# A change to a kernel

A Trainium2 kernel in raw Bass. Each change is traced through the code before it is run; then its result is given, and at the end why.

## The inputs

From the reference program:

~~~python
D_MODEL = 2048
BATCH = 1
SEQ = 256
DEPTH = 1
CHUNK = 64
D_MIX = D_MODEL
NORM_EPS = 1e-6
DSA_WIDTH = D_MIX // 2
DSA_HEAD_DIM = 128
DSA_HEADS = DSA_WIDTH // DSA_HEAD_DIM
IDX_HEADS = 16
IDX_DIM = 64
TOPK_MAX = 256
ROPE_THETA = 10000.0
RWKV_WIDTH = D_MIX - DSA_WIDTH
RWKV_HEAD_DIM = 64
RWKV_HEADS = RWKV_WIDTH // RWKV_HEAD_DIM
DECAY_LORA = 64
AICL_LORA = 64
GATE_LORA = 160
GN_EPS = 64e-5
N_GROUPS = 4
EXPERTS_PER_GROUP = 4
N_EXPERTS = N_GROUPS * EXPERTS_PER_GROUP
TOP_K_IN_GROUP = 2
D_EXPERT = 512
DSA_SPLITS = (DSA_WIDTH, DSA_WIDTH, DSA_WIDTH, IDX_HEADS * IDX_DIM, IDX_DIM, IDX_HEADS)
RWKV_SPLITS = (RWKV_WIDTH, DECAY_LORA, RWKV_WIDTH, RWKV_WIDTH, AICL_LORA, GATE_LORA)
DSA_COLS = sum(DSA_SPLITS)
RWKV_COLS = sum(RWKV_SPLITS)
IN_COLS = DSA_COLS + RWKV_COLS
A_HEADS = 8
A_EXPAND = 128
A_HEAD_V = 128
A_WIDTH = A_HEADS * A_EXPAND
A_CHUNK = 16
B_GROUPS = ((128, 1), (512, 4), (2048, 16))
B_HEADS_PER_GROUP = 4
B_HEAD_DIM = 64
C_WIDTH = 768
def setup_inputs(seed=0):
    out = dict(first_inputs(seed))
    for name, value in second_inputs(seed + 1).items():
        if name != "x":
            out[name + "_2"] = value
    return out
def setup_inputs(seed=0):
    import zlib
    import numpy as np
    out = dict(_drawn_inputs(seed))
    spreads = {}
    factors = {'q_gain': 7.277,
     'k_gain': 8.0,
     'k_k': 22.336,
     'k_a': 3.0,
     'ln_x_w': 6.824,
     'ln_x_b': 26.91,
     'b_route_group': 8.0,
     'b_route_expert': 29.315,
     'rel_bias_2': 49.662,
     'mix_norm_pre_2': 5.194,
     'mix_norm_post_2': 86.251,
     'b_gate_2': 37.926,
     'hgrn_norm_w_2': 53.989,
     'conv_b_2': 64.0,
     'conv_ln_g_2': 200.0,
     'conv_ln_b_2': 200.0,
     'mlp_norm_pre_2': 21.656,
     'mlp_norm_post_2': 88.651,
     'g_ffn': 4.797}
    for name, (base, spread) in spreads.items():
        noise = np.random.default_rng([zlib.crc32(name.encode()), seed]).standard_normal(out[name].shape)
        drawn = base * np.exp(spread * noise) if base else spread * noise
        out[name] = __import__('jax').numpy.asarray(drawn.astype(out[name].dtype))
    for name, factor in factors.items():
        out[name] = (out[name] * factor).astype(out[name].dtype)
    return out
~~~

## The kernel

This version passes the check below. Parts that the changes do not touch are left out, as marked.

~~~python
from contextlib import ExitStack
import numpy as np
import concourse.bass as bass
from concourse import mybir
F32 = mybir.dt.float32
F32R = mybir.dt.float32r
U32 = mybir.dt.uint32
ALU = mybir.AluOpType
ACT = mybir.ActivationFunctionType
AX = mybir.AxisListType
P = 128
D = 2048
S = 256
T = S // P
KT = D // P
RING = 8
FEW = 4
KC = 4
NB = 512
# ... lines 20 to 30 left out
NG, EPG = 4, 4
NE = NG * EPG
FE = 512
SLICES = 16
GH, GK = 8, 128
GW = GH * GK
# ... lines 37 to 75 left out
def rotary(width):
# ... lines 77 to 79 left out
    both = np.stack([np.cos(ang.astype(np.float64)), np.sin(ang.astype(np.float64))])
# ... lines 81 to 104 left out
def over(ap, axis, n):
    a = ap.unsqueeze(axis)
    shape = list(a.shape)
    shape[axis] = n
    return a.broadcast_to(shape)
class Steps:
    def __init__(self, engine, sem):
        self.engine, self.sem, self.n = engine, sem, 0
# ... lines 113 to 117 left out
class Ring:
    def __init__(self, nc, sem, buf):
        self.buf = buf
        self.full = [sem(f"slot{i}_full") for i in range(RING)]
        self.free = [sem(f"slot{i}_free") for i in range(RING)]
        self.loads, self.uses = [0] * RING, [0] * RING
# ... lines 124 to 130 left out
    def first(self, sp, src, slots=RING, begin=0, view=None):
# ... lines 132 to 135 left out
    def rest(self, sp, src, iters, body, slots=RING):
        per, base = body // slots, [n - 1 for n in self.loads]
# ... lines 138 to 142 left out
        for j in range(slots, body):
            ap = src(iters - 1, j)
            self.load(sp, j % slots, ap, base[j % slots] + (iters - 1) * per + j // slots + 1, ap.shape[-1])
        for n in range(slots):
            self.loads[n] = base[n] + iters * per
    def done(self, engine, j, i, body, slots=RING):
        engine.wait_ge(self.free[j % slots], i * (body // slots) + (self.uses[j % slots] + j // slots + 2))
    def used(self, iters, body, slots=RING):
        for n in range(slots):
# ... lines 152 to 163 stand in the diff
        tt = slice(t * P, (t + 1) * P)
        return self.a[0][:, k, tt], self.a[1][:, k, tt]
    def begin_scalar(self, sc, cols=lambda j: NB):
        for q in range(4):
            ks = slice(q * KC, (q + 1) * KC)
            self.nc.scalar.copy(self.a[0][:, ks], self.act[:, ks]).then_inc(self.act_hi, 1)
            if q < 2:
                self.hi(sc, q, 0, cols(q))
# ... lines 172 to 189 left out
    def chunks(self, make, engine, i, first, last, cols=lambda j: NB):
# ... lines 191 to 200 left out
    def hi_half(self, sc, j, half, i, cols=NB):
        ring, slot = self.ring, j % self.slots
        if half == 0:
            sc.wait_ge(ring.full[slot], i * (16 * (self.body // self.slots)) + 16 * (ring.uses[slot] + j // self.slots + 1))
# ... lines 205 to 208 left out
        self.nc.scalar.copy(self.w[0][:, self._half(j, half), :, 0:cols],
                            self.view[:, slot, ks, 0:cols]).then_inc(self.hi_done, 1)
    def hi(self, sc, j, i, cols=NB):
        for half in range(2):
            self.hi_half(sc, j, half, i, cols)
# ... lines 214 to 218 left out
    def lo(self, ve, j, i, cols=NB):
        for half in range(2):
            self.lo_half(ve, j, half, i, cols)
    def use_half(self, pe, j, half, out, parts, k0, first, last, cols=NB, tiles=T, i=0):
# ... lines 223 to 232 left out
        mm.then_inc(self.half_used if half == 0 else self.ring.free[j % self.slots], 1)
    def use(self, pe, j, i, out, parts, k0, first, last, cols=NB, tiles=T):
        if not self.ready:
            pe.wait_ge(self.act_lo, k0 // KC + 1)
        for half in range(2):
            self.use_half(pe, j, half, out, parts, k0, first and half == 0, last and half == 1, cols, tiles, i)
# ... lines 239 to 255 left out
class Chip:
    def __init__(self, nc, ctx, dram):
        self.nc, self.dram = nc, dram
        self.psum = ctx.enter_context(nc.psum_tensor("psum", [P, 8, 512], F32))
        self.const = ctx.enter_context(nc.sbuf_tensor("const", [P, MAIN], F32))
        self.ring = Ring(nc, lambda n: ctx.enter_context(nc.semaphore(n)),
                         ctx.enter_context(nc.sbuf_tensor("ring", [P, RING, KC, NB], F32)))
        self.cols = ctx.enter_context(nc.sbuf_tensor("cols", [P, P], F32))
        self.warm = ctx.enter_context(nc.sbuf_tensor("warm", [P, 1], F32))
    def c(self, name):
        at, n = COL[name]
# ... lines 267 to 269 left out
class Stage:
    def __init__(self, chip, name):
        self.chip, self.name, self.ctx, self.sems = chip, name, ExitStack(), []
    def __enter__(self):
        return self
    def __exit__(self, *error):
        if error[0] is None:
            for sem in self.sems:
# ... lines 278 to 285 stand in the diff
    def steps(self, engine, name):
        return Steps(engine, self.sem(name))
CC = {}
_n = 0
for _k, _r in (("g_mix", KT), ("g_ffn", KT), ("mix_norm_pre_2", KT), ("mlp_norm_pre_2", KT), ("c_2", KT),
# ... lines 291 to 295 left out
    nc, ring, d = chip.nc, chip.ring, chip.dram
# ... lines 297 to 333 left out
class Normed:
    def __init__(self, chip, st, x, y, sums, out, gain, shift=None):
        self.chip, self.x, self.y, self.sums, self.out, self.gain, self.shift = chip, x, y, sums, out, gain, shift
        self.mean, self.rs, self.tmp = (st.sb(f"n_{n}", [P, T]) for n in ("mean", "rs", "tmp"))
        self.dve, self.asked, self.rooted, self.scaled, self.turned, self.left, self.left2 = (
            st.sem(f"n_{n}") for n in ("dve", "asked", "rooted", "scaled", "turned", "left", "left2"))
        self.groups = KT // 2
# ... lines 341 to 350 left out
        at = slice(q * NB, (q + 1) * NB)
# ... lines 352 to 395 left out
class Modulation:
    def __init__(self, chip, ctx):
        nc = chip.nc
        self.chip, self.used, self.loaded, self.left, self.start = chip, 0, 0, 0, 0
        self.row = ctx.enter_context(nc.sbuf_tensor("ada_row", [P, NB], F32))
        self.copied, self.stored = (ctx.enter_context(nc.semaphore(f"ada_{n}")) for n in ("copied", "stored"))
        at = CC["c_2"][0]
        self.c = lambda k: chip.cols[:, at + k:at + k + 1].broadcast_to([P, 32])
        self.bank = lambda part: chip.psum[:, 7]
    def source(self, i, j):
        part, k = divmod(self.loaded + j, KT)
        w = self.chip.dram["w_ada_2"][0]
        return w[k * P:(k + 1) * P, part * D:(part + 1) * D].rearrange("p (b n) -> p b n", n=NB)
    SPARE = 48
    def spares(self, st, tiles, conditioned):
        self.tiles, self.conditioned = tiles, conditioned
# ... lines 412 to 414 left out
    def spare_sync(self, sp):
        for j in range(self.SPARE):
# ... lines 417 to 419 left out
            sp.dma_start(self.tiles[j % 2], self.source(0, j)).then_inc(self.filled[j % 2], 16)
# ... lines 421 to 434 left out
    def spare_scalar(self, sc):
        for part in range(self.SPARE // KT):
            yield self.spare_tick(part * KT + KT - 1) + 1
            sc.wait_ge(self.spent, part * KT + KT)
# ... lines 439 to 442 left out
        ring = self.chip.ring
# ... lines 444 to 446 left out
        ring, n = self.chip.ring, (upto - self.start) // RING
        ring.loads, ring.uses = [x + n - 1 for x in self.loads], [x + n for x in self.uses]
# ... lines 449 to 452 left out
    def use(self, pe, n):
        ring, nc = self.chip.ring, self.chip.nc
        for j in range(self.used, self.used + n):
            part, k = divmod(j, KT)
            if k == 0 and part:
                pe.wait_ge(self.copied, part)
            pe.wait_ge(ring.full[j % RING], 16 * (self.uses[j % RING] + (j - self.start) // RING + 1))
            self.product(pe, j, ring.buf[:, j % RING]).then_inc(ring.free[j % RING], 1)
        self.used += n
# ... lines 462 to 467 left out
    def leave(self, sc):
        last = self.left * KT + KT - 1
        sc.wait_ge(self.chip.ring.free[last % RING], self.uses[last % RING] + (last - self.start) // RING + 2)
# ... lines 471 to 482 left out
def rwkv(chip, mixT, x1, vt, bonus, ada):
    nc, d, bank = chip.nc, chip.dram, chip.psum
# ... lines 485 to 494 left out
    with Stage(chip, "rw") as st:
# ... lines 496 to 512 left out
        low = pool_[:, 10240:10240 + 4 * S].rearrange("p (j s) -> p j s", j=4)
# ... lines 514 to 540 left out
        at = lambda r0, a, n: d["proj1"][r0:r0 + S, DSA_COLS + a:DSA_COLS + a + n].rearrange("(t p) n -> p t n", p=P)
        mu_of = lambda a, n: row(d["rwkv_shift_mix"][:, a:a + n])
        with nc.Block() as block:
# ... lines 544 to 583 left out
            def _(ve):
# ... lines 585 to 638 left out
                wide = lambda n, m: over(over(mask(n), 1, m), 1, 2)
# ... lines 640 to 937 left out
ORDER_OUT = [(0, 0), (0, 1), (1, 0), (1, 1), (0, 2), (0, 3), (1, 2), (1, 3)] + [(b, c) for b in (2, 3) for c in range(KC)]
def mix_output(chip, mixT, x1, vt, bonus, ada, weights, next_weights):
    nc, d, ring, bank = chip.nc, chip.dram, chip.ring, chip.psum
    body, turns_at, spare = len(ORDER_OUT), 3, 8
# ... lines 942 to 946 left out
    last = lambda b: max(j for j, at in enumerate(ORDER_OUT) if at[0] == b)
    spare_slot = lambda n: FEW + n % FEW
    ada.end(72)
    with Stage(chip, "wout") as st:
        split = Split(st, ring, mixT, body, slots=FEW)
        lnr = st.sb("lnr", [P, 2, AW])
        norm, stat, newton = (st.sb(n, [P, T, RH]) for n in ("norm", "stat", "newton"))
        x_in, left, rows_in, dve, centred, squared, asked, rooted, ready, turned, moved = (
            st.sem(n) for n in ("x_in", "left", "rows_in", "dve", "centred", "squared", "asked", "rooted", "ready",
                                "turned", "moved"))
        with nc.Block() as block:
# ... lines 958 to 977 left out
            def _(pe):
                def turn_rows():
                    pe.wait_ge(ready, 1)
# ... lines 981 to 1003 left out
            def _(sc):
                hi = lambda first, end: split.chunks(split.hi, sc, 0, first, end)
# ... lines 1006 to 1025 left out
            def _(ve):
# ... lines 1027 to 1056 left out
                nc.vector.tensor_tensor(sq, y, gate, ALU.mult).then_inc(ready, 1)
# ... lines 1058 to 1060 left out
                for j in range(5, body + 2):
                    if j < body:
                        lo(j, j + 1)
                    if j - 2 in [last(b) for b in range(D // NB)]:
                        if j - 2 == last(0):
                            ve.wait_ge(x_in, 16)
                        leave(ORDER_OUT[j - 2][0])
        ring.used(1, body, FEW)
        for s in range(FEW, RING):
            ring.uses[s] += spare // FEW
# ... lines 1071 to 1076 stand in the diff
    def __init__(self, chip, st):
        self.d = chip.dram
        self.w, self.b = st.sb("w", [P, KT, NG + NE]), st.sb("b", [P, NG + NE])
        self.masks = st.sb("masks", [P, NCONST - RT0])
        self.w_in, self.b_in, self.masks_in = (st.sem(n) for n in ("w_in", "b_in", "masks_in"))
# ... lines 1082 to 1088 left out
def normed_parts(chip, name, x, y, parts, gain, ada, inputs):
    nc, bank = chip.nc, chip.psum
    with Stage(chip, name) as st:
# ... lines 1092 to 1096 left out
        with nc.Block() as block:
# ... lines 1098 to 1126 left out
            def _(pe):
                ada.use(pe, 8)
                pe.wait_ge(scaled, T)
                for g in range(groups):
# ... lines 1131 to 1133 left out
                        k, t = 2 * g + q // T, q % T
                        mm = nc.tensor.transpose(bank[:, g % 4, q * P:(q + 1) * P], y[:, t, k * P:(k + 1) * P],
                                                 chip.c("ident"))
# ... lines 1137 to 1160 stand in the diff
    N = NG + NE
    with Stage(chip, "route") as st:
        w, b, masks, w_in, b_in, masks_in = inputs.w, inputs.b, inputs.masks, inputs.w_in, inputs.b_in, inputs.masks_in
        w_parts = [st.sb(f"w_{n}", [P, KT, N], F32R) for n in ("hi", "lo")]
# ... lines 1165 to 1168 left out
        sel, ep, emax = st.sb("sel", [P, T, EPG]), st.sb("ep", [P, T, EPG]), st.sb("emax", [P, T])
        big, kept, share = st.sb("big", [P, T, 8]), st.sb("kept", [P, T, 8]), st.sb("share", [P, T])
        tmp = st.sb("tmp", [P, T, NG, EPG])
        size, rank, of = st.sb("size", [P, NG]), st.sb("rank", [P, NG]), st.sb("of", [P, NG, NG])
        place, mine, where = st.sb("place", [P, T]), st.sb("mine", [P, T]), st.sb("where", [P, T, NG])
        ahead, orders = st.sb("ahead", [P, T, NG]), st.sb("orders", [P, NG])
        slots = st.sb("slots", [P, T, SLOTS], F32R)
        exact = slots[:].bitcast(F32)
        y_hi, y_lo = (st.sb(f"y_{n}", [P, T, D], F32R) for n in ("hi", "lo"))
# ... lines 1178 to 1188 left out
        with nc.Block() as block:
# ... lines 1190 to 1261 left out
            def _(ve):
# ... lines 1263 to 1338 left out
                for k in range(KT):
                    ve.wait_ge(hi_made, k + 1)
                    for src in (slice(AT[BOTH], SLOTS), slice(0, AT[BOTH])):
                        at = slice(LOW[BOTH], LOW[1]) if src.start else slice(LOW[1], T * SLOTS)
                        ins = nc.vector.scalar_tensor_tensor(rt.slot_parts[:, k, at], gather(k)[:, src], gain[:, k:k + 1],
                                                             rt.slot_parts[:, k, src].bitcast(F32), ALU.mult,
# ... lines 1345 to 1347 left out
                for r in range(1, NG):
                    n, at = CAP[r], (r - 1) * S
                    step(nc.vector.tensor_copy(back[0:n, r - 1], bank[0:n, 3 + at // 512, at % 512:at % 512 + S]))
# ... lines 1351 to 1358 stand in the diff
    last = len(ROUNDS) - 1
    body = len(ROUNDS) * one
    base = lambda s: n_up + s * one
    rank = lambda s: ROUNDS[s][0]
    tiles = lambda s: T if rank(s) == 0 else 1
    rows = lambda s: P if rank(s) == 0 else CAP[rank(s)]
    both = lambda s: rank(s) == BOTH
    wide = lambda s: T * rows(s) if both(s) else rows(s)
    half = CAP[BOTH]
# ... lines 1368 to 1375 stand in the diff
            st.sem(n) for n in ("mod_in", "mod_dve", "mod_turned", "mod_made", "squared"))
        act_done, he_done, turned, heT_hi, heT_lo, added, placed, returned = (
            st.sem(n) for n in ("act_done", "he_done", "turned", "heT_hi", "heT_lo", "added", "placed", "returned"))
        below, gated, upped = (st.sem(n) for n in ("below", "gated", "upped"))
        def parts(s):
            if rank(s) == 0:
                return split.parts
            at, low_at = (slice(x[rank(s)], x[rank(s)] + wide(s)) for x in (AT, LOW))
            if both(s):
                return lambda k, t: (rt.slot_parts[:, k, at], None)
            return lambda k, t: (rt.slot_parts[:, k, at], rt.slot_parts[:, k, low_at])
        def he_parts(s):
            if both(s):
                return lambda k, t: (heT[0][:, k, 0:wide(s)], None)
            return lambda k, t: tuple(x[:, k, t * P:t * P + rows(s)] for x in heT)
        flat = lambda k: bank[:, 4 + k].rearrange("p (k s) -> p k s", k=2)
        one_tile = bank[:, 4].rearrange("p (k s) -> p k s", k=KC)
        with nc.Block() as block:
            @block.sync
            def _(sp):
                chunk = expert_chunk(sp, rt, source)
                sp.wait_ge(ada.stored, 16 * 6)
                sp.dma_start(mod_rows, d["mod"][0:1].rearrange("a (r p) -> (a r) p", p=P)).then_inc(mod_in, 16)
                sp.dma_start(mod_bias, d["b_ada_2"].rearrange("a (r p) -> (a r) p", p=P)).then_inc(mod_in, 16)
                ring.rest(sp, chunk, 1, body)
# ... lines 1401 to 1425 stand in the diff
                    for k in range(KC):
                        for t in range(tiles(s)):
                            at = (k % 2 * T + t if rank(s) == 0 else k) * P
                            mm = nc.tensor.transpose(bank[:, 4 + (k // 2 if rank(s) == 0 else 0), at:at + n],
                                                     he[0:n, t, k * P:(k + 1) * P], chip.c("ident")[0:n, 0:n])
                    mm.then_inc(turned, 1)
                def give_back(s, b, low_bank):
                    r, n = rank(s), wide(s)
                    if b == 0:
                        pe.wait_ge(added, 4 * s + 4)
                        pe.wait_ge(heT_lo, s + 2)
                    if b > 1:
                        pe.wait_ge(returned, 4 * (r - 1) + b - 1)
                    for t in range(T):
                        mm = nc.tensor.matmul(bank[:, low_bank + b % 2 * 2 + t], back[0:n, r - 1, t * P:(t + 1) * P],
# ... lines 1441 to 1461 stand in the diff
                def f(s, j):
                    n = rows(s)
                    ring.done(sc, j, 0, body)
                    if both(s):
                        nc.scalar.copy(he[0:half, 1], bank[half:2 * half, 0]).then_inc(below, 1)
                        return
                    nc.scalar.activation(he[0:n, 0:tiles(s)], bank[0:n, 0:tiles(s)], ACT.Silu).then_inc(act_done, 1)
                def gated_silu(s):
                    sc.wait_ge(gated, ROUNDS[s][1] + 1)
                    nc.scalar.activation(he[0:half, 0], he[0:half, 0], ACT.Silu).then_inc(act_done, 1)
                def below_up(s, j):
                    ring.done(sc, j, 0, body)
                    nc.scalar.copy(he[0:half, 1], bank[half:2 * half, 2]).then_inc(below, 1)
                def turned_hi(s):
                    sc.wait_ge(turned, s + 1)
                    if rank(s) == 0:
                        for k in range(2):
                            ins = nc.scalar.copy(heT[0][:, 2 * k:2 * k + 2], flat(k))
                    else:
                        ins = nc.scalar.copy(heT[0][:, :, 0:rows(s)], one_tile[:, :, 0:rows(s)])
                    ins.then_inc(heT_hi, 1)
                hi(0, 0, 6)
                f(0, 3)
# ... lines 1485 to 1500 stand in the diff
                for b in range(4):
                    sc.wait_ge(returned, 4 * (rank(last - 1) - 1) + b + 1)
# ... lines 1503 to 1508 left out
            def _(ve):
# ... lines 1510 to 1530 left out
                def turned_lo(s):
# ... lines 1532 to 1541 left out
                    ins.then_inc(heT_lo, 1)
                def add(s, b, j):
                    n, cols = wide(s), slice(b * NB, (b + 1) * NB)
                    ring.done(ve, j, 0, body)
                    if rank(s) == 0:
                        if 0 < s < last and ends(s - 1):
                            ve.wait_ge(returned, 4 * (rank(s - 1) - 1) + b + 1)
                        ins = nc.vector.tensor_tensor(x1[:, :, cols], x1[:, :, cols], bank[:, low(s, b):low(s, b) + 2],
                                                      ALU.add)
                    elif ROUNDS[s][1] == 0:
                        ins = nc.vector.tensor_copy(sums[0:n, cols], bank[0:n, low(s, b)])
                    else:
                        ve.wait_ge(added, 4 * s)
                        ins = nc.vector.tensor_tensor(sums[0:n, cols], sums[0:n, cols], bank[0:n, low(s, b)], ALU.add)
                    ins.then_inc(added, 1)
                def give_back(s, b, low_bank):
                    cols, at = slice(b * NB, (b + 1) * NB), low_bank + b % 2 * 2
                    ve.wait_ge(placed, 4 * (rank(s) - 1) + b + 1)
                    if low_bank == 0:
                        ve.wait_ge(added, 4 * last + b + 1)
                    nc.vector.tensor_tensor(x1[:, :, cols], x1[:, :, cols], bank[:, at:at + 2], ALU.add).then_inc(returned, 1)
# ... lines 1563 to 1566 left out
                lo(0, n_up, n_up + 2)
# ... lines 1568 to 1570 left out
                ve.sem_inc(mod_made, 1)
                for part, name in ((1, "mix_norm_pre_2"), (4, "mlp_norm_pre_2")):
                    g, c0 = modc[:, part * KT:(part + 1) * KT], CC[name][0]
# ... lines 1574 to 1589 stand in the diff
                        lo(base(last), 2 + b, 3 + b)
                    add(last, b, base(last) + b)
                    give_back(last - 1, b, 0)
        ring.used(1, body)
def feed_forward(chip, act, out, weights, per, x, squares0, gain, shift, part, post):
    nc, ring, bank, d = chip.nc, chip.ring, chip.psum, chip.dram
# ... lines 1596 to 1598 left out
    n_up = 4
    one = n_up + KC
    body, last = one * per, SLICES - 1
    rounds, left = divmod(last, per)
    pair = lambda b: 4 if b % 2 == 0 else 6
    base = lambda e: n_up + e * one
    at = lambda i, e, step, first: i * (per * step) + (e * step + first)
    with Stage(chip, "mlp") as st:
        split = Split(st, ring, act, body)
        n_sums = st.sb("n_sums", [P, T, 2])
        norm = Normed(chip, st, x, out, n_sums[:], act, gain, shift)
        r_ss, r_rs, r_nt = (st.sb(n, [P, T]) for n in ("r_ss", "r_rs", "r_nt"))
        r_dve, r_asked, r_rooted, r_summed, n_summed, cleared = (
# ... lines 1612 to 1618 stand in the diff
        ss, rs, nt = (st.sb(n, [P, T]) for n in ("ss", "rs", "nt"))
        rows_in, dve, squared, asked, rooted, summed, stored = (
            st.sem(n) for n in ("rows_in", "dve", "squared", "asked", "rooted", "summed", "stored"))
        he_parts = lambda k, t: tuple(x[:, k, t * P:(t + 1) * P] for x in heT)
# ... lines 1623 to 1629 left out
        with nc.Block() as block:
            @block.sync
            def _(sp):
                ring.first(sp, weights, RING, FEW)
                sp.wait_ge(split.act_lo, KT // KC)
# ... lines 1635 to 1645 left out
            def _(pe):
                def up(i, j0):
                    for j in range(n_up):
                        split.use(pe, j0 + j, i, lambda t, j=j: bank[:, 2 * (j // KC) + t], split.parts,
                                  j % KC * KC, j % KC == 0, j % KC == KC - 1)
                def down(i, e, j0):
                    pe.wait_ge(heT_lo, at(i, e, 1, 1))
                    for b in range(4):
                        if b > 0:
                            pe.wait_ge(added, at(i, e, 4, b))
                        split.use(pe, j0 + b, i, lambda t, b=b: bank[:, pair(b) + t], he_parts, 0, True, True)
                def turn_he(i, e):
                    pe.wait_ge(he_done, at(i, e, 1, 3))
                    for k in range(KC):
                        for t in range(T):
                            q = k % 2 * T + t
                            mm = nc.tensor.transpose(bank[:, 4 + k // 2, q * P:(q + 1) * P],
                                                     he[:, t, k * P:(k + 1) * P], chip.c("ident"))
                    mm.then_inc(turned, 1)
                def step(i, e):
                    up(i, base(e))
                    down(i, e, base(e) + n_up)
                    pe.wait_ge(added, at(i, e, 4, 4))
# ... lines 1669 to 1676 left out
            def _(sc):
                hi = lambda i, j0, first, end: split.chunks(split.hi, sc, i, j0 + first, j0 + end)
                def f(i, e, j):
                    ring.done(sc, j, i, body)
                    sc.wait_ge(he_done, at(i, e, 1, 2))
                    nc.scalar.activation(act_[:], bank[:, 0:2], ACT.Relu).then_inc(act_done, 1)
# ... lines 1683 to 1708 left out
                for b in range(D // NB):
                    if b == D // NB - 1:
                        nc.scalar.activation(warm[:], chip.c("ones")[:, 0:1], ACT.Sqrt)
                    sc.wait_ge(added, final + b + 1)
# ... lines 1713 to 1719 left out
            def _(ve):
                lo = lambda i, j0, first, end: split.chunks(split.lo, ve, i, j0 + first, j0 + end)
                def f(i, e):
                    ve.wait_ge(act_done, at(i, e, 1, 2))
                    nc.vector.tensor_tensor(he[:], act_[:], act_[:], ALU.mult).then_inc(he_done, 1)
                def turned_lo(i, e):
# ... lines 1726 to 1730 left out
                    ins.then_inc(heT_lo, 1)
                def add(i, e, b, j):
                    ring.done(ve, j, i, body)
                    ve.wait_ge(added, at(i, e, 4, b + 1))
                    cols = slice(b * NB, (b + 1) * NB)
                    nc.vector.tensor_tensor(out[:, :, cols], out[:, :, cols], bank[:, pair(b):pair(b) + 2],
                                            ALU.add).then_inc(added, 1)
# ... lines 1738 to 1764 left out
                ve.sem_inc(added, 1)
# ... lines 1766 to 1781 left out
                ve.wait_ge(added, final + 4)
# ... lines 1783 to 1798 left out
class Ticks:
    def __init__(self, *parts):
        self.now, self.parts = 0, [[part, next(part)] for part in parts]
# ... lines 1802 to 1807 left out
        while any(due is not None for _, due in self.parts):
            self()
class Rooms:
    def __init__(self, chip, st):
        self.slots = chip.ring.buf[:, FEW:].rearrange("p s k n -> p (s k n)")
        self.work = None
        self.tab, self.most, self.total = st.sb("tab", [BUCKETS + 1, BH]), st.sb("most", [P, 2, 1]), st.sb("total", [P, 2, 1])
# ... lines 1815 to 1820 left out
class BiasRows:
    def __init__(self, chip, st, rooms):
        self.chip = chip
        self.vec = tiled(rooms.flat(0, BH * BVEC), BVEC)
        self.tabw = tiled(rooms.flat(BH * BVEC, BH * P), P)[0:BUCKETS + 1]
        self.hot = tiled(rooms.flat(BH * BVEC + BH * P, len(GROUPS) * BVEC), BVEC)[0:BUCKETS + 1]
        self.tab = rooms.tab
        self.tab_in, self.dve, self.wide, self.made, self.vecs, self.stored = (
            st.sem(n) for n in ("tab_in", "tab_dve", "wide", "bias_made", "vecs", "rows_out"))
# ... lines 1830 to 1838 left out
    def tensor(self, pe):
        yield 4
        pe.wait_ge(self.wide, 1)
# ... lines 1842 to 1847 left out
    def vector(self, ve):
# ... lines 1849 to 1854 left out
        ve.sem_inc(self.wide, 1)
# ... lines 1856 to 1859 left out
class Convolution:
    C0, PAD = 4 * GW + 3 * BW, CK - 1
    TAPS = 11
    def __init__(self, chip, st, rooms, yT, start, stored):
        self.chip, self.start, self.stored = chip, start, stored
# ... lines 1865 to 1885 left out
        for x, at in ((self.a, self.C0), (self.g, self.C0 + CW)):
            sp.dma_start(x, d["proj2"][:, at:at + CW].rearrange("(t p) n -> p t n", p=P)).then_inc(self.ag_in, 16)
    def tensor(self, pe, bias):
        chip, nc, bank = self.chip, self.chip.nc, self.chip.psum
# ... lines 1890 to 1909 left out
        nc, bank = self.chip.nc, self.chip.psum
# ... lines 1911 to 1925 left out
        nc, bank, acc, step = self.chip.nc, self.chip.psum, self.acc, Steps(ve, self.dve)
# ... lines 1927 to 1967 left out
class Recurrence:
    LEVELS, FIRST, EACH = 8, 24, 4
    TURNS = (3, 3, 4, 5, 6, 7, 7, 8)
    def __init__(self, chip, st, rooms, yT, start, stored):
        self.chip, self.yT, self.start, self.stored = chip, yT, start, stored
        heads = lambda a: tiled(a, S)
        wide = lambda a: tiled(a, GW)
# ... lines 1975 to 1980 left out
        self.at, self.at01 = tiled(rooms.flat(2 * W, GH * T * P), P), tiled(rooms.slot(0, 0, GH * P), P)
# ... lines 1982 to 1995 left out
        self.after = start + self.FIRST + self.EACH * self.LEVELS
# ... lines 1997 to 2019 left out
        nc, bank = self.chip.nc, self.chip.psum
        for g, (src, _) in enumerate(self.turns):
# ... lines 2022 to 2062 left out
        nc, bank, step = self.chip.nc, self.chip.psum, Steps(sc, self.act)
# ... lines 2064 to 2071 left out
        for g, (_, dst) in enumerate(self.turns):
# ... lines 2073 to 2112 left out
    def vector(self, ve):
        nc, bank, step = self.chip.nc, self.chip.psum, Steps(ve, self.dve)
        at_, n = CC["hgrn_lb_logits_2"]
        logits = self.chip.cols[:, at_:at_ + n]
        e, lb, la, l1, kT, pre, suf, qh, kh, at = (self.e, self.lb, self.la, self.l1, self.kT, self.pre, self.suf, self.qh,
                                                   self.kh, self.at)
# ... lines 2119 to 2153 left out
        ve.sem_inc(self.ready, 1)
# ... lines 2155 to 2162 left out
        for lvl in range(self.LEVELS):
# ... lines 2164 to 2172 left out
            if lvl < self.LEVELS - 1:
# ... lines 2174 to 2176 left out
                lo, hi = self.halves(suf, lvl)[0], self.halves(pre, lvl)[1]
# ... lines 2178 to 2180 left out
                ve.sem_inc(self.ready, 1)
# ... lines 2182 to 2206 left out
class DilatedAttention:
    EACH = 5
    def __init__(self, chip, st, rooms, yT, start, stored):
        self.chip, self.yT, self.start, self.stored = chip, yT, start, stored
# ... lines 2211 to 2242 left out
        chip, nc, bank, n3 = self.chip, self.chip.nc, self.chip.psum, len(GROUPS)
# ... lines 2244 to 2246 left out
        for g, (src, _) in enumerate(self.turns):
# ... lines 2248 to 2292 left out
        nc, bank, n3 = self.chip.nc, self.chip.psum, len(GROUPS)
        for g, (_, dst) in enumerate(self.turns):
# ... lines 2295 to 2318 left out
        nc, bank, n3, step = self.chip.nc, self.chip.psum, len(GROUPS), Steps(ve, self.dve)
# ... lines 2320 to 2340 left out
SPANS = ((0, GH), (GH, GH + 2), (GH + 2, KT))
def gate_rows(d, g):
    return d["proj1"][1:1 + S, g * NB:(g + 1) * NB].rearrange("(t p) n -> p t n", p=P)
class Merge:
    def __init__(self, chip, st, rooms, yT, part, post):
        self.chip, self.yT, self.post = chip, yT, post
        self.at = slice(part * D, (part + 1) * D)
        self.merged = yT[:].rearrange("p (t k) s -> p t (k s)", t=T)
# ... lines 2349 to 2355 stand in the diff
         self.squared, self.left) = (
            st.sem(f"mg_{n}") for n in ("used", "taken", "dve", "turned", "m_hi", "m_lo", "row_in", "rows_in", "row_made",
                                        "squared", "left"))
    def wide(self, bank):
        return tiled(bank, S)
# ... lines 2361 to 2363 left out
def second_mixers(chip, x1, yT, gain, shift, sums, squares, weights, next_weights):
    nc, ring, d, bank = chip.nc, chip.ring, chip.dram, chip.psum
    n_in = len(BLOCKS)
    body = (WO0 + ROUNDS2) * KC
# ... lines 2368 to 2371 left out
    with Stage(chip, "mx") as st:
        split = Split(st, ring, yT, body, slots=FEW)
# ... lines 2374 to 2378 left out
        rooms.work = early.enter_context(nc.sbuf_tensor("mx_work", [P, n_work], F32))
# ... lines 2380 to 2391 left out
        with nc.Block() as block:
# ... lines 2393 to 2430 left out
            def _(pe):
                tick = Ticks(rows_.tensor(pe), conv.tensor(pe, rows_), hg.tensor(pe, conv), da.tensor(pe, hg))
                def stream(j, n, c, half):
                    gate, width = n >= n_in, cols(j)
# ... lines 2435 to 2446 left out
                def product(j, i, q, half):
                    k = RANGES[q] * KC + half * split.HALF
                    b = next(b for b, (lo, hi) in enumerate(SPANS) if lo <= k < hi)
                    first, last = k == (0, GH, 12)[b], k == (GH - 2, GH, 10)[b]
# ... lines 2451 to 2495 left out
            def _(sc):
# ... lines 2497 to 2523 left out
                for j in range(body):
                    n, c = divmod(j, KC)
                    g = n - n_in + 1
                    for half in range(2):
# ... lines 2528 to 2546 left out
                        if ABC0 < n <= WO0 and c == 1 and half == 1:
# ... lines 2548 to 2550 left out
                            for h in range(2):
                                sc.wait_ge(mg.turned, 2 * i + h + 1)
                                nc.scalar.copy(mg.parts[0][:, 4 * i + 2 * h:4 * i + 2 * h + 2],
                                               mg.wide(bank[:, 6 + h])).then_inc(mg.m_hi, 1)
# ... lines 2555 to 2627 left out
class SparseAttention:
    A, B, C, E = 46, 68, 104, 156
    def __init__(self, chip, st, pool, lent, qkT, mixT, in_dram):
        self.chip, self.mixT, self.in_dram = chip, mixT, in_dram
# ... lines 2632 to 2636 left out
        at = 3 * T * AW
# ... lines 2638 to 2647 left out
        self.ss, self.rs, self.rt = (st.sb(n, [P, 2, T, NH]) for n in ("ss", "rs", "rt"))
# ... lines 2649 to 2694 left out
        src, _ = self.turn_of(g)
# ... lines 2696 to 2700 left out
        nc, bank = self.chip.nc, self.chip.psum
# ... lines 2702 to 2770 left out
    def scalar(self, sc):
        nc, bank = self.chip.nc, self.chip.psum
        keys = lambda t: (t + 1) * P
        wide = lambda b: bank[:, b].rearrange("p (k s) -> p k s", k=2)
# ... lines 2775 to 2857 left out
        nc, bank, step = self.chip.nc, self.chip.psum, Steps(ve, self.dve)
# ... lines 2859 to 2954 left out
def first_stream(chip, pool, sums, qkT, actT, gain, weights, dst, first_row, ada):
    nc, ring, d, bank = chip.nc, chip.ring, chip.dram, chip.psum
    blocks = len(BLOCKS1)
    body = blocks * KC
    rows = dst[first_row:first_row + S].rearrange("(t p) (b n) -> b p t n", p=P, n=W1)
    pair = lambda n: slice(n % 2 * T, n % 2 * T + T)
    tiles = lambda a: a.rearrange("p (t n) -> p t n", t=T)
    flat = ring.buf[:].rearrange("p s k n -> p (s k n)")
    with Stage(chip, "in1") as st:
        split = Split(st, ring, actT, body, slots=FEW, width=W1, view=ring.packed(W1, FEW))
# ... lines 2965 to 3055 left out
    up = d["w_e_up"][0].rearrange("e (c k p) n -> e c p k n", p=P, k=KC)
    down = d["w_e_down"][0].rearrange("e (k p) (b n) -> e b p k n", p=P, n=NB)
    def staggered(i, j, n_up, per):
        one = n_up + KC
# ... lines 3060 to 3079 left out
        is_up, f, q = staggered(i, j, 4, 2)
# ... lines 3081 to 3091 left out
        chip = Chip(nc, ctx, d)
# ... lines 3093 to 3158 left out
~~~

## The check

Each version is built for the chip and then run in the instruction-level simulator with its race detector on. The run must end, and the outputs must be finite and agree with the reference within bounds. A version can fail by a data race, a semaphore race, a deadlock, NaN or inf, wrong values, a read of memory that it has not written, or a refusal by the build. The simulator fills memory that was never written with NaN and refuses most reads of bytes that still belong to an earlier tile.

## Change 1, to the kernel above

~~~diff
--- before.py
+++ after.py
@@ -152,12 +152,12 @@
             self.uses[n] += iters * body // slots
 class Split:
     HALF = KC // 2
-    def __init__(self, stage, ring, act, body, ready=None, slots=RING, width=NB, view=None):
+    def __init__(self, stage, ring, act, body, ready=None, slots=RING, width=NB, view=None, align=512):
         self.view = ring.buf if view is None else view
         self.ring, self.act, self.body, self.nc = ring, act, body, stage.chip.nc
         self.ready, self.slots = ready is not None, slots
-        self.w = [stage.sb(f"w_{n}", [P, 4, self.HALF, width], F32R) for n in ("hi", "lo")]
-        self.a = ready if self.ready else [stage.sb(f"a_{n}", [P, KT, S], F32R) for n in ("hi", "lo")]
+        self.w = [stage.sb(f"w_{n}", [P, 4, self.HALF, width], F32R, align) for n in ("hi", "lo")]
+        self.a = ready if self.ready else [stage.sb(f"a_{n}", [P, KT, S], F32R, align) for n in ("hi", "lo")]
         self.hi_done, self.lo_done, self.half_used, self.act_hi, self.act_lo = (
             stage.sem(n) for n in ("hi_done", "lo_done", "half_used", "act_hi", "act_lo"))
     def parts(self, k, t):
@@ -278,8 +278,8 @@
                 self.chip.nc.gpsimd.sem_clear(sem)
                 self.chip.nc.release_semaphore(sem)
         return self.ctx.__exit__(*error)
-    def sb(self, name, shape, dt=F32):
-        return self.ctx.enter_context(self.chip.nc.sbuf_tensor(f"{self.name}_{name}", shape, dt))
+    def sb(self, name, shape, dt=F32, align=32):
+        return self.ctx.enter_context(self.chip.nc.sbuf_tensor(f"{self.name}_{name}", shape, dt, align_bytes=align))
     def sem(self, name):
         self.sems.append(self.chip.nc.alloc_semaphore(f"{self.name}_{name}"))
         return self.sems[-1]
@@ -1071,6 +1071,7 @@
         ada.used += spare
 CAP, AT = (0, P, 86, 64), (0, 0, P, P + 86)
 SLOTS = AT[3] + CAP[3]
+PITCH, ALIGN = 280, 64
 BOTH = 3
 LOW = (0, SLOTS + CAP[3], SLOTS + CAP[3] + P, SLOTS)
 class RouteInputs:
@@ -1137,24 +1138,21 @@
                     mm.then_inc(turned, 1)
 class Routing:
     def __init__(self, ctx, nc):
-        sb = lambda n, s, dt=F32: ctx.enter_context(nc.sbuf_tensor(f"rt_{n}", s, dt))
-        self.parts = [sb(f"a_{n}", [P, KT, S], F32R) for n in ("hi", "lo")]
-        self.slot_parts = sb("s", [P, KT, T * SLOTS], F32R)
+        sb = lambda n, s, dt=F32, align=32: ctx.enter_context(nc.sbuf_tensor(f"rt_{n}", s, dt, align_bytes=align))
         self.order = sb("order", [P, NG], mybir.dt.int32)
         self.share, self.slot_share = sb("share", [P, T, EPG]), sb("slot_share", [P, NG, EPG])
+        self.parts = [sb(f"a_{n}", [P, KT, S], F32R, ALIGN) for n in ("hi", "lo")]
+        self.slot_parts = sb("s", [P, KT, T * PITCH], F32R)
 def expert_chunk(sp, rt, source):
-    n_up, one, last = 8, 12, len(ROUNDS) - 1
+    n_up, one = 8, 12
     group = [sp.value_load(rt.order[0:1, r:r + 1], min_val=0, max_val=NG - 1) for r in range(NG)]
     def chunk(i, j):
-        s, q = divmod(j - n_up, one)
-        if s < 0:
-            s, q = 0, j
-        elif s < last and q < n_up:
+        s, at = divmod(j - n_up, one)
+        is_up, q = order_of(s)[at] if s >= 0 else UP[j]
+        if is_up:
             s = s + 1
-        else:
-            q = q if s == last else q - n_up
-            return source(2, group[ROUNDS[s][0]] * EPG + ROUNDS[s][1], q)
-        return source(q // KC, group[ROUNDS[s][0]] * EPG + ROUNDS[s][1], q % KC)
+            return source(q // KC, group[ROUNDS[s][0]] * EPG + ROUNDS[s][1], q % KC)
+        return source(2, group[ROUNDS[s][0]] * EPG + ROUNDS[s][1], q)
     return chunk
 def route(chip, y, rt, back, gain, ada, inputs, source):
     nc, d, bank = chip.nc, chip.dram, chip.psum
@@ -1351,8 +1349,16 @@
                     step(nc.vector.tensor_copy(rt.slot_share[0:n, r], bank[0:n, 1, r * EPG:(r + 1) * EPG]))
                 n, at = CAP[BOTH], (BOTH - 1) * S
                 step(nc.vector.tensor_copy(back[n:2 * n, BOTH - 1], bank[0:n, 3 + at // 512, at % 512:at % 512 + S]))
-ROUNDS = ((1, 0), (1, 1), (1, 2), (1, 3), (0, 0), (2, 0), (2, 1), (2, 2),
-          (2, 3), (0, 1), (3, 0), (3, 1), (0, 2), (3, 2), (3, 3), (0, 3))
+ROUNDS = ((1, 0), (1, 1), (1, 2), (1, 3), (2, 0), (2, 1), (2, 2), (2, 3),
+          (3, 0), (0, 0), (3, 1), (0, 1), (3, 2), (0, 2), (3, 3), (0, 3))
+UP, DOWN = [(True, q) for q in range(8)], [(False, b) for b in range(4)]
+APART = UP + DOWN
+MIXED = UP[0:2] + DOWN[0:1] + UP[2:5] + DOWN[1:2] + UP[5:8] + DOWN[2:4]
+def order_of(s):
+    if s == len(ROUNDS) - 1:
+        return DOWN
+    returns = s > 0 and ROUNDS[s - 1][0] > 0 and ROUNDS[s - 1][1] == EPG - 1
+    return MIXED if {ROUNDS[s][0], ROUNDS[s + 1][0]} == {0, BOTH} and not returns else APART
 def experts(chip, x1, rt, back, he, sums, ada, mod, modc, squares, source, next_weights):
     nc, ring, bank, d = chip.nc, chip.ring, chip.psum, chip.dram
     n_up, one = 8, 12
@@ -1368,8 +1374,8 @@
     low = lambda s, b: (4 if b % 2 == 0 else 6) if rank(s) == 0 else 4 + b
     ends = lambda s: rank(s) > 0 and ROUNDS[s][1] == EPG - 1
     with Stage(chip, "moe") as st:
-        split = Split(st, ring, None, body, ready=rt.parts)
-        heT = [st.sb(f"heT_{n}", [P, KC, S], F32R) for n in ("hi", "lo")]
+        split = Split(st, ring, None, body, ready=rt.parts, align=ALIGN)
+        heT = [st.sb(f"heT_{n}", [P, KC, S], F32R, ALIGN) for n in ("hi", "lo")]
         n_mod = 6 * KT
         mod_rows, mod_bias = (mod[0:n_mod, n * P:(n + 1) * P] for n in range(2))
         mod_in, mod_dve, mod_turned, mod_made, squared = (
@@ -1401,25 +1407,24 @@
                 ring.first(sp, next_weights, FEW)
             @block.tensor
             def _(pe):
-                def up(s, j0, ended=None):
-                    for j in range(n_up):
-                        split.use(pe, j0 + j, 0, lambda t, j=j: bank[0:wide(s), 2 * (j // KC) + t], parts(s),
-                                  j % KC * KC, j % KC == 0, j % KC == KC - 1, tiles=tiles(s))
-                        if ended is not None and j % 2:
-                            give_back(ended, j // 2, 4)
-                def down(s, j0, ended=None, behind=None):
-                    pe.wait_ge(heT_lo, s + 1)
-                    for b in range(4):
-                        if behind is not None and b == (1 if rank(s) == 0 else 2):
-                            pe.wait_ge(returned, 4 * rank(behind))
-                        if b == 1 and s:
-                            pe.wait_ge(added, 4 * s)
-                        if b > 1 and rank(s) == 0:
-                            pe.wait_ge(added, 4 * s + b - 1)
-                        split.use(pe, j0 + b, 0, lambda t, b=b: bank[0:wide(s), low(s, b) + t], he_parts(s), 0, True, True,
-                                  tiles=tiles(s))
-                        if ended is not None:
-                            give_back(ended, b, 0)
+                def up(s, q, j):
+                    split.use(pe, j, 0, lambda t: bank[0:wide(s), 2 * (q // KC) + t], parts(s),
+                              q % KC * KC, q % KC == 0, q % KC == KC - 1, tiles=tiles(s))
+                def down(s, b, j, ended=None):
+                    if b == 0:
+                        pe.wait_ge(heT_lo, s + 1)
+                        if ended is not None and s < last:
+                            pe.wait_ge(returned, 4 * rank(ended) - 1)
+                        if s == 0:
+                            pe.wait_ge(mod_made, 1)
+                    if ended is not None and s < last and b == (1 if rank(s) == 0 else 2):
+                        pe.wait_ge(returned, 4 * rank(ended))
+                    if b == 1 and s:
+                        pe.wait_ge(added, 4 * s)
+                    if b > 1 and rank(s) == 0:
+                        pe.wait_ge(added, 4 * s + b - 1)
+                    split.use(pe, j, 0, lambda t: bank[0:wide(s), low(s, b) + t], he_parts(s), 0, True, True,
+                              tiles=tiles(s))
                 def turn_he(s):
                     n = rows(s)
                     pe.wait_ge(he_done, s + 1)
@@ -1441,21 +1446,25 @@
                                               sums[0:n, b * NB:(b + 1) * NB], start=True, stop=True)
                     mm.then_inc(placed, 1)
                 split.begin_tensor(pe)
-                up(0, 0)
+                for q in range(n_up):
+                    up(0, q, q)
                 turn_he(0)
                 pe.wait_ge(mod_dve, 1)
                 nc.tensor.transpose(bank[:, 7, 0:n_mod], mod_rows, chip.c("ident")[0:n_mod, 0:n_mod]).then_inc(mod_turned, 1)
-                for s in range(last):
+                for s in range(last + 1):
                     ended = s - 1 if s and ends(s - 1) else None
-                    up(s + 1, base(s), ended)
-                    if ended is not None:
-                        pe.wait_ge(returned, 4 * rank(ended) - 1)
-                    if s == 0:
-                        pe.wait_ge(mod_made, 1)
-                    down(s, base(s) + n_up, behind=ended)
-                    pe.wait_ge(added, 4 * s + (3 if rank(s) == 0 else tiles(s + 1)))
-                    turn_he(s + 1)
-                down(last, base(last), last - 1)
+                    for at, (is_up, q) in enumerate(order_of(s)):
+                        if is_up:
+                            up(s + 1, q, base(s) + at)
+                        else:
+                            down(s, q, base(s) + at, ended)
+                        if ended is not None and s < last and is_up and q % 2:
+                            give_back(ended, q // 2, 4)
+                        if s == last:
+                            give_back(ended, q, 0)
+                    if s < last:
+                        pe.wait_ge(added, 4 * s + (3 if rank(s) == 0 else tiles(s + 1)))
+                        turn_he(s + 1)
             @block.scalar
             def _(sc):
                 hi = lambda j0, first, end: split.chunks(split.hi, sc, 0, j0 + first, j0 + end)
@@ -1485,16 +1494,16 @@
                 hi(0, 6, n_up + 2)
                 for s in range(last):
                     turned_hi(s)
-                    hi(base(s), 2, 6)
-                    f(s + 1, base(s) + 3)
-                    if both(s + 1):
-                        hi(base(s), 6, 7)
-                        gated_silu(s + 1)
-                        hi(base(s), 7, n_up + 2)
-                        below_up(s + 1, base(s) + n_up - 1)
-                        hi(base(s), n_up + 2, one + 2)
-                    else:
-                        hi(base(s), 6, one + 2)
+                    order = order_of(s)
+                    gate_at, up_at = order.index(UP[KC - 1]), order.index(UP[n_up - 1])
+                    for at in range(one):
+                        hi(base(s), at + 2, at + 3)
+                        if at == gate_at:
+                            f(s + 1, base(s) + at)
+                        if both(s + 1) and at == gate_at + 1:
+                            gated_silu(s + 1)
+                        if both(s + 1) and at == up_at:
+                            below_up(s + 1, base(s) + at)
                 turned_hi(last)
                 hi(base(last), 2, KC)
                 chip.warm_root()
@@ -1574,16 +1583,17 @@
                     step(nc.vector.scalar_tensor_tensor(g, g, 1.0, chip.cols[:, c0:c0 + KT], ALU.add, ALU.mult))
                 for s in range(last):
                     turned_lo(s)
-                    for b in range(4):
-                        lo(base(s), 2 + 2 * b, 4 + 2 * b)
-                        if s and ends(s - 1):
-                            give_back(s - 1, b, 4)
-                        if b == 1 and both(s + 1):
+                    ended = s - 1 if s and ends(s - 1) else None
+                    for at, (is_up, q) in enumerate(order_of(s)):
+                        lo(base(s), at + 2, at + 3)
+                        if ended is not None and is_up and q % 2:
+                            give_back(ended, q // 2, 4)
+                        if both(s + 1) and (is_up, q) == UP[KC - 1]:
                             gate_sum(s + 1)
-                    f(s + 1)
-                    for b in range(4):
-                        lo(base(s), n_up + 2 + b, n_up + 3 + b)
-                        add(s, b, base(s) + n_up + b)
+                        if (is_up, q) == UP[n_up - 1]:
+                            f(s + 1)
+                        if not is_up:
+                            add(s, q, base(s) + at)
                 turned_lo(last)
                 for b in range(4):
                     if b < 2:
@@ -1612,7 +1622,7 @@
             st.sem(n) for n in ("r_dve", "r_asked", "r_rooted", "r_summed", "n_summed", "cleared"))
         half_row = lambda h: slice(h * (D // 2), (h + 1) * (D // 2))
         act_, he = st.sb("act", [P, T, FE]), st.sb("he", [P, T, FE])
-        heT = [st.sb(f"heT_{n}", [P, KC, S], F32R) for n in ("hi", "lo")]
+        heT = [st.sb(f"heT_{n}", [P, KC, S], F32R, 512) for n in ("hi", "lo")]
         act_done, he_done, turned, heT_hi, heT_lo, added = (
             st.sem(n) for n in ("act_done", "he_done", "turned", "heT_hi", "heT_lo", "added"))
         weight, squares, warm = st.sb("weight", [P, D]), st.sb("squares", [P, T, D // NB]), st.sb("warm", [P, 1])
@@ -2349,7 +2359,7 @@
         one = T * NB
         self.gate = [[tiled(rooms.slot(0, (3 * n + b) * one, one), NB) for b in range(3)] for n in range(2)]
         self.row, self.bias, self.weight = (rooms.slot(0, at, D) for at in (6 * one, 0, 3 * one))
-        self.parts = [st.sb(f"m_{n}", [P, KT, S], F32R) for n in ("hi", "lo")]
+        self.parts = [st.sb(f"m_{n}", [P, KT, S], F32R, 512) for n in ("hi", "lo")]
         self.junk = st.sb("junk", [P, NB])
         self.gates_in = [st.sem(f"gates_in{n}") for n in range(2)]
         (self.used, self.taken, self.dve, self.turned, self.m_hi, self.m_lo, self.row_in, self.rows_in, self.row_made,
~~~

### Trace

1. Hunks in order.
- `Split`: new `align=512`, passed for `w` and `a`.
- `Stage.sb`: `align=32`, passed as `align_bytes`.
- `PITCH, ALIGN = 280, 64` added.
- `Routing`: allocation order altered; `slot_parts` becomes `[P, KT, T * PITCH]`. `expert_chunk` takes load order from `order_of`.
- `ROUNDS` reordered; `UP`, `DOWN`, `APART`, `MIXED`, `order_of` added.
- `experts`: alignment 64; the PE's `up`/`down` become one chunk per call, driven by `order_of` (banks 0-7; `returned`, `added`, `heT_lo`, `mod_made`).
- Scalar loop: per-position `hi`, `f`, `gated_silu`, `below_up`. Vector loop: per-position `lo`, `give_back`, `gate_sum`, `f`, `add`.
- `feed_forward` and `Merge`: alignment 512.

2. Shapes. `SLOTS` = 128+86+64 = 278 and `T * SLOTS` = 556. `LOW` = (0, 342, 470, 278), ending at 470+86 = 556. The new row is 560 words, so four words per k are padding. Does a reader touch them? `parts(s)` reads `AT[r]` or `LOW[r]` plus `wide(s)`: at most 470+86 = 556. The rank-3 read is 214 to 342, inside the slots and the `LOW[BOTH]` part. The printed writer ends at `T * SLOTS`. No printed read reaches words 556-559.

3. Space. `slot_parts` goes from 16*556*4 = 35584 to 16*560*4 = 35840 bytes, +256, and each aligned tensor may add under 512. The stage totals are left out, so no sum can be formed. Growth is small.

4. Orders. The last index is 15. `order_of(s)`: s=0..3 and 5..7 give rank sets such as {1}, {1,2}, {2}, {2,3}: `APART`. s=4 and s=8 have `returns` true: `APART`. s=9..14 alternate ranks 0 and 3, with previous rounds not ending a rank: `MIXED`. s=15: `DOWN`. `ends` holds at 3, 7, 14, so `ended` is set at s = 4, 8, 15; never inside `MIXED`.

5. Loads against uses. j<8 gives s=-1 and `UP[j]`, then s becomes 0. j=8: s=0, at=0, up of round 1, q=0; PE calls `up(1, 0, base(0)=8)`. j=118 = 8+12*9+2: s=9, at=2, `MIXED[2]` = down 0 of round 9; PE calls `down(9, 0, 118)`. j=191: s=15, at=3, down 3. Body = 16*12 = 192. Both sides use the same table, so each chunk matches its consumer.

6. `APART` rounds against the removed code. Scalar: positions 0-3 issue `hi` 2..5 then `f` with position 3; position 4 issues `hi` 6 then `gated_silu`; position 7 issues `hi` 9 then `below_up`. These match the old groups. Vector: `give_back` falls after `lo` 3, 5, 7, 9; `gate_sum` after `lo` 5; `f` after `lo` 9; `add(b)` after `lo` 10+b. Equal to the old order.

7. The removed PE waits. `returned >= 4*rank-1`, `mod_made`, and the `behind` wait now stand inside `down`, the first two at b==0 after `heT_lo >= s+1`. Could that wait block? Vector raises `mod_made` before its loop, and `turned_lo(0)` is in the loop, so both arrive.

8. Sums reuse at s=4. Add(4,b) is `tensor_copy` into `sums`, because rank 2 now follows rank 1 directly. Does it overwrite sums still read by the give-back matmul? Vector runs `give_back(3, 0..3, 4)` at positions 1, 3, 5, 7, each with `ve.wait_ge(placed, b+1)`. The matmuls of all four give-backs have ended before position 8. For s=8, `placed` reaches 8 likewise. PE `give_back` at b=0 waits `added` 16 and `heT_lo` 5; both come without needing a later PE instruction. Down(4,0) waits `returned` 3, freeing banks 4 and 5; b==2 waits 4, freeing 6 and 7. Down(8) waits 7 and 8.

9. `MIXED` positions: 0 U0, 1 U1, 2 D0, 3 U2, 4 U3, 5 U4, 6 D1, 7 U5, 8 U6, 9 U7, 10 D2, 11 D3. `gate_at`=4, `up_at`=9. Banks: ups use 0-3, downs 4-7, so the interleaved accumulations share no bank. Each down is a complete group (`True, True`), so no open group is cleared.

10. Bank reuse, s=9 (rank 0) then 10 (rank 3). D0 writes 4 and 5 after `heT_lo` 10; round 8's adds from 4 and 5 were covered by `added >= 32+tiles(9)` = 34 before `turn_he(9)`. D1 writes 6, 7 after `added >= 36`. D2 writes 4, 5 after 37, D3 writes 6, 7 after 38. `turn_he(10)` writes bank 4 after 39, so D2's add has finished. Round 10: D0 bank 4, D1 bank 5 after `added >= 40`. Then `turn_he(11)` writes 4 and 5 after 42, D0 and D1's adds. Upward banks: up(s+1) follows `turn_he(s)`, which waits `he_done >= s+1`, after the old gates were consumed.

11. Is the vector `f(s+1)` early, since U7 moved from position 7 to 9? Its body is left out. Before the call, vector issues `lo(base+11)`. `w` holds four halves, two chunks, so chunk 11 occupies the places of chunk 9, and its overwrite needs PE's finished use of chunk 9. The wait is in an unprinted line, but the same spacing stood before: `lo` up to n_up+2 ahead of `f` for U7 at 7. `gate_sum` at position 4 follows `lo` 6, which needs U3 at 4. Scalar's `f` and `below_up` name their position through `ring.done`: base+4 and base+9, the right ones.

12. Deadlock in `MIXED`? PE at position p needs hi and lo for p, issued at position p-2. Vector at 2 does `lo` 4 then `add` for D0, needing PE only to 2. Vector at 4 needs `below` from scalar's `f`, needing PE to 4. Scalar at 5 needs `gated` from vector at 4. Vector at 9 needs `act_done` (and possibly the second `below`); scalar at 9 needs PE to 9, whose lo came at vector position 7. PE D2 needs `added` 4s+1 from vector position 2; D3 needs 4s+2 from position 6. Every wait points backwards; no cycle.

13. Buffers across the overlap. `he` is rewritten by scalar at position 4 while downs of s continue, but downs read `heT`, and `turned_hi(s)` waited `turned >= s+1`. `heT` is rewritten only after `turned >= s+2`, and that transpose follows D3 on PE; the Trainium skill's TensorE page states that matmuls start and complete in program order.

14. Same-engine x1 hazards. The Trainium skill's VectorE page says the drain does not protect a read-after-write on that engine. Rank-0 `add(s,b)` waits on `returned` only if `ends(s-1)`, which never holds now for 0<s<15. What orders x1 from give_back(7) to add(9)? PE down(8,2) waits `returned >= 8`, and vector's add(8,2) waits `ring.done` of that use. What orders add(9) to add(11)? add(10) waits `added >= 40`, covering round 9. add(12) waits 48 and covers add(11); add(14) waits 56 and covers add(13). Sums add(10) on add(8) is covered by 40.

15. Last round. give_back(14,b,0) uses banks 0-3 after `added` 60 and `heT_lo` 16; `returned` waits 9 and 10 for b=2, 3 follow the eight earlier returns. Vector waits `placed` 9+b and `added` 61+b before adding to x1. Scalar waits on 4*(3-1)+b+1. These agree.

16. Alignments alter addresses only. Whether `align_bytes` is accepted, and whether the padding fits, are builder matters no printed line contradicts.

17. Forecast: no race, stale read or cycle was found. The riskiest new access is vector `f(s+1)` on banks 2-3 with U7 at position 9; `lo(base(s), at + 2, at + 3)` ahead of it closes it. The residual risk is SBUF space and the unprinted vector bodies. A pass is expected.

Verdict before the run: it passes the check (chance of passing: 80 in 100).

### Result

The version passed the check. It also gave the right result on a Trainium2 chip.

## Why change 1 passed

A near version deadlocked:

~~~text
DeadlockException: Deadlock detected!
simulate(): machine quiescent with 19 timeline(s) still parked — deadlock:
  core 0 I-11756: parked on SemWait { wait: SyncWait { sync_type: semaphore, id: 143, ant_name: Some("moe_returned"), wait_mode: sem_ge_imm, wait_value: Some(7), wait_reg: None }, receive_overhead_ns: 12 }
  core 0 I-14038: parked on SemWait { wait: SyncWait { sync_type: semaphore, id: 128, ant_name: Some("moe_half_used"), wait_mode: sem_ge_imm, wait_value: Some(109), wait_reg: None }, receive_overhead_ns: 8 }
[cut]
~~~

From that version to this one:

~~~diff
--- before.py
+++ after.py
@@ -1358,5 +1358,6 @@
     if s == len(ROUNDS) - 1:
         return DOWN
-    return MIXED if {ROUNDS[s][0], ROUNDS[s + 1][0]} == {0, BOTH} else APART
+    returns = s > 0 and ROUNDS[s - 1][0] > 0 and ROUNDS[s - 1][1] == EPG - 1
+    return MIXED if {ROUNDS[s][0], ROUNDS[s + 1][0]} == {0, BOTH} and not returns else APART
 def experts(chip, x1, rt, back, he, sums, ada, mod, modc, squares, source, next_weights):
     nc, ring, bank, d = chip.nc, chip.ring, chip.psum, chip.dram
~~~

The easiest place to break is `s` = 8. `ROUNDS[8]` is `(3, 0)` and `ROUNDS[9]` is `(0, 0)`, so the rank set is `{0, BOTH}`, while `ROUNDS[7]` is `(2, 3)`, so `ended` is 7. Before down 0 the tensor queue waits `pe.wait_ge(returned, 4 * rank(ended) - 1)`, value 7. It must first have issued the give-backs for `b` = 0, 1 and 2, which follow odd-numbered ups.

`MIXED` places down 0 after ups 0 and 1 only. One give-back precedes the wait, so `returned` can reach 5. The give-backs that would raise it to 7 come later on the same queue.

The near version lacks `returns` and gives round 8 `MIXED`. The message shows `moe_returned` parked at 7; of the printed waits on `returned` that are reached, only this one asks for 7. The park on `moe_half_used` is likely an operand producer held behind it; the line setting 109 is left out.

Here `and not returns` makes round 8 `APART`. All four give-backs, which follow ups 1, 3, 5 and 7, are issued before down 0, so vector can raise `returned` to 7 before down 0 and to 8 before down 2. Other rounds with `ended` set are 4 (`APART`) and the last (`DOWN`, where the wait is skipped). The rule, an in-order queue waiting for its own later work, comes from the code and the message.

The trace in hindsight. The forecast was right. Step 4 decided it: `ended` is set at 4, 8 and 15, "never inside `MIXED`". Step 8 adds that the matmuls of the four give-backs end before position 8, so the waits for 7 and 8 are met. Step 7 asks whether the moved waits could block, but answers only for `mod_made` and `heT_lo`; the `returned` part is closed in step 8. Step 17 names vector `f(s+1)` as the riskiest access, while the near version broke at the order of round 8. Steps 10, 11 and 12 lean partly on left-out vector bodies and half-buffer waits. The pass settles, for the simulator and the build, the doubts about space, `align_bytes` and those bodies; the right result on the chip is reported separately.

To carry over. When a schedule interleaves two kinds of work on one in-order queue, check for every round, above all those with extra duties such as give-backs, that each semaphore wait comes after the work on that queue that its count depends on.
